# Conditioned transformer block: latent attention, gated linear attention, convolutional feed-forward

A Trainium2 kernel in Tile, and a series of changes to it. Each change is traced through the code, then its result is given.

The kernel normalises and modulates 512 latent and 256 context tokens, projects them into a low-rank attention branch and a gated linear attention branch, merges both, and adds a gated feed-forward part. Most products are computed by `mm3`, which takes each fp32 operand as a high and a low `F32R` part, made by `split`, and accumulates three matmuls in PSUM. Most weights pass through the three `raw` slots and the four `whi`/`wlo` pairs, while longer-lived activations share the 30 slots of `s4`. PSUM holds four single-bank `pb` tiles and two double-bank `p2` tiles; ScalarE and VectorE evacuate them into SBUF. Dependencies between tile accesses order the engines, and a tile takes its slot at its first write and gives it up after its last access.

## The inputs

The reference program's inputs, by name, type and shape:

~~~text
x: float32 [1, 512, 1024]
c: float32 [1, 1024]
ctx: float32 [1, 256, 1024]
c_ctx: float32 [1024]
w_ada: float32 [1, 1024, 6144]
b_ada: float32 [1, 6144]
norm1_g: float32 [1, 1024]
w_in: float32 [1, 1024, 4800]
q_norm_g: float32 [1, 384]
w_uq: float32 [1, 384, 768]
kv_norm_g: float32 [1, 256]
w_ukv: float32 [1, 256, 1024]
gla_w_decay: float32 [1, 2, 16, 512]
gla_b_decay: float32 [1, 2, 512]
gla_norm_g: float32 [1, 128]
w_br_mla: float32 [1, 512, 1024]
w_br_gla: float32 [1, 512, 1024]
w_out: float32 [1, 1024, 1024]
norm2_g: float32 [1, 1024]
w_up: float32 [1, 1024, 5632]
conv_w: float32 [1, 3, 3, 2816]
conv_b: float32 [1, 2816]
w_down: float32 [1, 2816, 1024]
final_g: float32 [1024]
~~~

## The kernel

This version passes the check below. Parts that the changes do not touch are left out, as marked.

~~~python
from contextlib import ExitStack
import numpy as np
import concourse.bass as bass
import concourse.tile as tile
from concourse import mybir
from concourse._compat import with_exitstack
F32 = mybir.dt.float32
F32R = mybir.dt.float32r
I32 = mybir.dt.int32
AF = mybir.ActivationFunctionType
ALU = mybir.AluOpType
AX = mybir.AxisListType
T = 512
C = 256
D = 1024
KT = 8
NH = 8
GH = 4
FF = 2816
NF = FF // 128
EPS = 1e-6
ATT_SCALE = 96.0 ** -0.5
GQ_SCALE = 128.0 ** -0.5
CQ, CKV, CKR, CGQ, CGK, CGV, CGR, CLOW, CGA, CGB = (
    0, 384, 640, 672, 1184, 1696, 2208, 2720, 2752, 3776)
ROWS = [("c", 8), ("c_ctx", 8), ("norm1_g", 8), ("b_ada", 48), ("q_norm_g", 3), ("kv_norm_g", 2),
# ... lines 27 to 32 left out
NROWS = _r
# ... lines 34 to 58 left out
NCONST = 128 * 2 + 64 + 2
@with_exitstack
def block_kernel(ctx: ExitStack, tc: tile.TileContext, p, out):
    nc = tc.nc
    V, A, G, PE, SY = nc.vector, nc.scalar, nc.gpsimd, nc.tensor, nc.sync
    cnt = [0]
    def tl(pool, shape, dt, tag, bufs=None):
        cnt[0] += 1
        kw = {} if bufs is None else {"bufs": bufs}
        return pool.tile(shape, dt, name=f"{tag}_{cnt[0]}", tag=tag, **kw)
    cpool = ctx.enter_context(tc.tile_pool(name="cpool", bufs=1))
    small = ctx.enter_context(tc.tile_pool(name="small", bufs=2))
    s4 = ctx.enter_context(tc.tile_pool(name="s4", bufs=30))
    st = ctx.enter_context(tc.tile_pool(name="st", bufs=4))
    psp = ctx.enter_context(tc.tile_pool(name="psp", bufs=4, space=bass.MemoryType.PSUM))
    A.preload_act_table_set("natural_log_exp_and_others")
    def pb():
        return tl(psp, [128, 512], F32, "pb", 4)
    def p2():
        return tl(psp, [128, 1024], F32, "p2", 2)
    def S4(shape, dt=F32R):
        return tl(s4, shape, dt, "s4")
    def S4f():
        return S4([128, 1024], F32)
    def sm(n, tag, bufs=2):
        return tl(small, [128, n], F32, tag, bufs)
    def raw_tile():
        return tl(st, [128, 1024], F32, "raw", 3)
    def whl():
        return tl(st, [128, 1024], F32R, "whi", 4), tl(st, [128, 1024], F32R, "wlo", 4)
    def f(ap):
        return ap.bitcast(F32)
    def tt(eng, out_, a, b, op):
        eng.tensor_tensor(out=out_, in0=a, in1=b, op=op)
    def sub(eng, out_, a, b):
        eng.tensor_tensor(out=out_, in0=a, in1=b, op=ALU.subtract)
    def split(hi, lo, src, eng=None):
        A.copy(hi, src)
        sub(eng or G, lo, src, f(hi))
    def mm3(o, sh, sl, mh, ml, first, last):
        PE.matmul(o, lhsT=sh, rhs=mh, start=first, stop=False)
        PE.matmul(o, lhsT=sh, rhs=ml, start=False, stop=False)
        PE.matmul(o, lhsT=sl, rhs=mh, start=False, stop=last)
    def mm(o, a, b, first=True, last=True):
        PE.matmul(o, lhsT=a, rhs=b, start=first, stop=last)
    def k3(t_, k, n):
        return t_[:, 0:k * n].rearrange("p (k n) -> p k n", k=k)
    def grp(ap, a):
        return ap.rearrange("p (a b) -> p a b", a=a)
    def rep(ap, a):
        return ap.rearrange("p (a b) -> p a b", a=1).broadcast_to([ap.shape[0], a, ap.shape[1]])
    def each(ap, n):
        return ap.rearrange("p (a b) -> p a b", b=1).broadcast_to([ap.shape[0], ap.shape[1], n])
# ... lines 112 to 139 left out
    def view(name):
        return p[name][0].rearrange("(k p) n -> p k n", p=128)
# ... lines 142 to 144 left out
    def load_cols(w, c0, n=128, k0=0, k1=KT):
        r = raw_tile()
        SY.dma_start(out=k3(r, k1 - k0, n), in_=w[:, k0:k1, c0:c0 + n])
        return r
    def split_w(r, n=1024, eng=None):
        h, l = whl()
        split(h[:, 0:n], l[:, 0:n], r[:, 0:n], eng)
        return h, l
# ... lines 153 to 166 left out
    def cols(name, j, n):
        return pcol[:, ROW0[name] + j:ROW0[name] + j + n]
    def col(name, j):
        return cols(name, j, 1)
    def mod_rows(o, piece):
        for rnd in range(2):
            for g in range(4):
                kt = 2 * g + rnd
                PE.matmul(o[32 * g:32 * g + 32, :], lhsT=cstat[:, kt, :], rhs=piece[:, kt, :],
                          start=(rnd == 0), stop=(rnd == 1))
    def mod_part(c0, acc, tile_):
        for k0 in (0, 4):
            r3 = k3(tile_(), 4, 256)
            SY.dma_start(out=r3, in_=w_ada[:, k0:k0 + 4, c0:c0 + 256])
            for k in range(4):
                c_ = cstat[:, k0 + k, 0:1]
                if k0 + k == 0:
                    V.tensor_scalar(out=acc, in0=r3[:, k, :], scalar1=c_, scalar2=None, op0=ALU.mult)
                else:
                    V.scalar_tensor_tensor(out=acc, in0=r3[:, k, :], scalar=c_, in1=acc, op0=ALU.mult, op1=ALU.add)
        return acc
    def mod_small(acc, dst, add_cols, mul_cols):
        ps = pb()
        for i in range(2):
            mm(ps[:, i:i + 1], acc[:, i * 128:(i + 1) * 128], ones[:, 0:1])
        tt(V, dst, ps[:, 0:2], add_cols, ALU.add)
        if mul_cols is not None:
            tt(V, dst, dst, mul_cols, ALU.mult)
    def mod_bcast(acc, dst):
        ps = pb()
        mm(ps[:, 0:256], ones, acc)
        tt(V, dst, dst, ps[:, 0:256], ALU.add)
    hTh = [S4([128, 2, 512]) for _ in range(4)]
    hTl = [S4([128, 2, 512]) for _ in range(4)]
    cTh = [S4([128, 4, 256]) for _ in range(2)]
    cTl = [S4([128, 4, 256]) for _ in range(2)]
    def lat(kt, a=0, n=512):
        return hTh[kt // 2][:, kt % 2, a:a + n], hTl[kt // 2][:, kt % 2, a:a + n]
    def cxt(kt, a=0, n=256):
        return cTh[kt // 4][:, kt % 4, a:a + n], cTl[kt // 4][:, kt % 4, a:a + n]
    def tok(kt, t):
        return lat(kt, t * 128, 128) if t < 4 else cxt(kt, (t - 4) * 128, 128)
    def proj(w, ps, tokens=lat, n=512):
        wh, wl = k3(w[0], 8, 128), k3(w[1], 8, 128)
        for k in range(KT):
            h_, l_ = tokens(k)
            mm3(ps[:, 0:n], wh[:, k, :], wl[:, k, :], h_, l_, k == 0, k == 7)
    LF = S4([128, 1024])
    lfs = LF[:, 0:768]
    WD = S4([128, 1024])
    wst, smask = WD[:, 0:512], f(WD)[:, 512:1024]
    oT = [None] * 4
    with tc.tile_pool(name="e1", bufs=1) as e1:
        def EK(n=768, dt=F32):
            return tl(e1, [128, n], dt, "kT", 4)
        def EP():
            return tl(e1, [128, 768], F32, "P", 4)
        qtab = tl(e1, [128, 512], F32, "qtab")
        X0 = tl(e1, [128, 512], F32, "X", 1)
        pk, pk2, pw = X0[:, 0:128], X0[:, 128:256], grp(X0[:, 256:512], 2)
        ktab = tl(e1, [128, 512], F32, "pl", 2)
        V.memset(cstat, 0.0)
        G.memset(f(WD), 0.0)
        def load_rows(eng, name, k):
            src = p[name]
            if name == "c_ctx":
                src = src.rearrange("(a b) -> a b", b=128)
            elif name == "gla_b_decay":
                src = src[0].rearrange("x (a b) -> (x a) b", b=128)
            else:
                src = src.rearrange("x (a b) -> (x a) b", b=128)
            r0 = ROW0[name]
            eng.dma_start(out=pk[r0:r0 + k, :] if r0 < NROW1 else pk2[r0 - NROW1:r0 - NROW1 + k, :], in_=src)
        def load_ada(j):
            a_, b_ = S4([128, 8, 128], F32), S4([128, 8, 128], F32)
            SY.dma_start(out=a_, in_=w_ada[:, :, j * 128:j * 128 + 128])
            SY.dma_start(out=b_, in_=w_ada[:, :, 1024 + j * 128:1024 + j * 128 + 128])
            return a_, b_
        kvw = [[S4([128, 4, 256]) for _ in range(2)] for _ in range(2)]
        def load_w(j):
            r = raw_tile()
            SY.dma_start(out=r[:, 0:640], in_=w_in[:, j, CQ:CQ + 640])
            split(kvw[j // 4][0][:, j % 4, :], kvw[j // 4][1][:, j % 4, :], r[:, 384:640])
            return split_w(r, 384)
        def load_x(t):
            x_t = S4([128, 1024], F32)
            src = p["x"][0, t * 128:(t + 1) * 128, :] if t < 4 else p["ctx"][0, (t - 4) * 128:(t - 3) * 128, :]
            SY.dma_start(out=x_t, in_=src)
            return x_t
        for i_, (name, k) in enumerate(ROWS):
            load_rows((A if i_ < 4 else G), name, k)
        SY.dma_start(out=cst, in_=p["consts"][:, 0:NCONST])
        xs = [load_x(t) for t in range(4)]
        junk = tl(e1, [128, 1024], mybir.dt.bfloat16, "ph", 2)
        def normalise(t0, n):
            ss = sm(n, f"ssx{n}")
            for t in range(n):
                A.activation(junk, xs[t0 + t], AF.Square, accum_out=ss[:, t:t + 1])
            r_ = rstd_exp(ss, n, 1.0 / D)
            for t in range(n):
                V.tensor_scalar(out=xs[t0 + t], in0=xs[t0 + t], scalar1=r_[:, t:t + 1], scalar2=None, op0=ALU.mult)
        ps0 = pb()
        PE.transpose(ps0[:, 0:NROW1], pk[0:NROW1, :], ident[0:NROW1, 0:NROW1])
        V.tensor_copy(pcol[:, 0:NROW1], ps0[:, 0:NROW1])
        cc = pcol[:, 0:16]
        se, sc_ = sm(16, "se", 1), sm(16, "sc_", 1)
        A.activation(se, cc, AF.Exp, scale=-1.0)
        V.tensor_scalar(out=se, in0=se, scalar1=1.0, scalar2=None, op0=ALU.add)
        V.reciprocal(sc_, se)
        tt(V, cstat[:, :, 0], cc[:, 0:8], sc_[:, 0:8], ALU.mult)
        tt(V, cstat[:, :, 1], cc[:, 8:16], sc_[:, 8:16], ALU.mult)
        for dst, j in ((b1sc, 8), (b2sc, 32)):
            V.tensor_scalar(out=dst, in0=pcol[:, ROW0["b_ada"] + j:ROW0["b_ada"] + j + 8], scalar1=1.0, scalar2=None,
                            op0=ALU.add)
        shc, scc = tl(small, [128, 8, 2], F32, "shc", 1), tl(small, [128, 8, 2], F32, "scc", 1)
        def modulation(j, ada):
            mp = pb()
            mod_rows(mp[:, 0:128], ada[0])
            mod_rows(mp[:, 128:256], ada[1])
            rows = EP()[:, 0:256]
            V.tensor_copy(rows, mp[:, 0:256])
            mm(mp[:, 256:258], rows[:, 0:128], sel)
            mm(mp[:, 258:260], rows[:, 128:256], sel)
            V.tensor_scalar(out=shc[:, j, :], in0=mp[:, 256:258], scalar1=col("b_ada", j), scalar2=None, op0=ALU.add)
            V.tensor_scalar(out=scc[:, j, :], in0=mp[:, 258:260], scalar1=b1sc[:, j:j + 1], scalar2=col("norm1_g", j),
                            op0=ALU.add, op1=ALU.mult)
        def modulated(j, ctx_):
            n = 2 if ctx_ else 4
            tp = pb()
            for t in range(n):
                PE.transpose(tp[:, t * 128:(t + 1) * 128], xs[4 * ctx_ + t][:, j * 128:(j + 1) * 128], ident)
            ht = EP()
            A.activation(ht[:, 0:128 * n], tp[:, 0:128 * n], AF.Identity, scale=scc[:, j, ctx_:ctx_ + 1],
                         bias=shc[:, j, ctx_:ctx_ + 1])
            h_, l_ = cxt(j) if ctx_ else lat(j)
            V.tensor_copy(h_, ht[:, 0:128 * n])
            sub(G if ctx_ else V, l_, ht[:, 0:128 * n], f(h_))
        def load_misc():
            r = raw_tile()
            r3 = k3(r, 8, 64)
            SY.dma_start(out=r3[:, :, 0:32], in_=w_in[:, :, CKR:CKR + 32])
            SY.dma_start(out=r3[:, :, 32:64], in_=w_in[:, :, CLOW:CLOW + 32])
            mh, ml_ = S4([128, 8, 128]), S4([128, 8, 128])
            src = k3(raw_tile(), 8, 128)
            V.tensor_copy(src[:, :, 0:32], r3[:, :, 0:32])
            sw_o = src[:, :, 32:64].rearrange("p k (a s d) -> p k a s d", a=2, s=2)
            sw_i = r3[:, :, 0:32].rearrange("p k (a s d) -> p k a s d", a=2, s=2)
            lo_o = src[:, :, 64:128].rearrange("p k (x u d) -> p k x u d", x=2, u=2)
            lo_i = r3[:, :, 32:64].rearrange("p k (x d) -> p k x d", x=2)
            for s in range(2):
                V.tensor_copy(sw_o[:, :, :, s, :], sw_i[:, :, :, 1 - s, :])
                V.tensor_copy(lo_o[:, :, :, s, :], lo_i)
            split(mh, ml_, src, V)
            return mh, ml_
        def decay_weights():
            r = raw_tile()
            for d in range(2):
                SY.dma_start(out=r[64 * d:64 * d + 16, 0:512], in_=p["gla_w_decay"][0, d])
            wd2 = S4([128, 2, 512])
            for d in range(2):
                rw = slice(64 * d, 64 * d + 16)
                split(wd2[rw, 0, :], wd2[rw, 1, :], r[rw, 0:512], V)
            for d in range(2):
                rw = slice(64 * d, 64 * d + 16)
                for n in range(3):
                    SY.dma_start(out=f(wst)[64 * d + 16 * n:64 * d + 16 * n + 16, :], in_=f(wd2)[rw, n % 2, :])
        ada = {0: load_ada(0)}
        wj = {0: load_w(0)}
        ada[1] = load_ada(1)
        normalise(0, 2)
        normalise(2, 2)
        modulation(0, ada[0])
        modulated(0, 0)
        accK, accQ, accR = p2(), p2(), pb()
        kb_ = [accK[:, 0:512], accK[:, 512:1024]]
        qb_ = [accQ[:, 0:512], accQ[:, 512:1024], accR]
        modulation(1, ada[1])
        def kv_w(j, k):
            return [kvw[j // 4][i][:, j % 4, k * 128:(k + 1) * 128] for i in range(2)]
        for j in range(8):
            if j + 2 < 8:
                ada[j + 2] = load_ada(j + 2)
            if j + 1 < 8:
                wj[j + 1] = load_w(j + 1)
                modulated(j + 1, 0)
            if j + 2 < 8:
                modulation(j + 2, ada[j + 2])
            if j == 5:
                G.dma_start(out=pw[:, 0, :], in_=p["conv_w"][0].rearrange("a b (c d) -> (a b c) d", d=128)[0:128])
                G.dma_start(out=pw[0:70, 1, :], in_=p["conv_w"][0].rearrange("a b (c d) -> (a b c) d", d=128)[128:198])
                G.dma_start(out=qtab, in_=p["consts"][:, NCONST:NCONST + 512])
                G.dma_start(out=ktab[0:64, :], in_=p["consts"][0:64, NCONST + 512:NCONST + 1024])
                mwh, mwl = load_misc()
            if j == 2:
                xs += [load_x(4), load_x(5)]
            if j == 3:
                normalise(4, 2)
                decay_weights()
            if j >= 4:
                modulated(2 * j - 8, 1)
                modulated(2 * j - 7, 1)
            if j == 6:
                ps1 = pb()
                n2 = NROWS - NROW1
                PE.transpose(ps1[:, 0:n2], pk2[0:n2, :], ident[0:n2, 0:n2])
                V.tensor_copy(pcol[:, NROW1:NROWS], ps1[:, 0:n2])
            h_, l_ = lat(j)
            for k in range(2):
                mm3(kb_[k], *kv_w(j, k), h_, l_, j == 0, j == 7)
            for k in range(3):
                ws = slice(k * 128, (k + 1) * 128)
                mm3(qb_[k], wj[j][0][:, ws], wj[j][1][:, ws], h_, l_, j == 0, j == 7)
        def spread(ps, r_, n):
            for t in range(n):
                mm(ps[:, t * 128:(t + 1) * 128], r_[:, t:t + 1].broadcast_to([128, 128]), ident)
        def squares(banks, n):
            sq = [EK() for _ in banks]
            for s_, b_ in zip(sq, banks):
                A.activation(s_[:, 0:128 * n], b_, AF.Square)
            return sq
        def factors(sq, n, width):
            ss = pb()
            for t in range(n):
                for k, s_ in enumerate(sq):
                    mm(ss[:, t:t + 1], s_[:, t * 128:(t + 1) * 128], ones[:, 0:1], k == 0, k == len(sq) - 1)
            return rstd_exp(ss[:, 0:n], n, 1.0 / width)
        kvLh, kvLl, kvC = S4([128, 2, 512]), S4([128, 2, 512]), S4([128, 4, 256])
        def kvl(k, t=None):
            if t is None:
                return (kvLh[:, k, :], kvLl[:, k, :]), (kvC[:, k, :], kvC[:, 2 + k, :])
            if t < 4:
                return kvLh[:, k, t * 128:(t + 1) * 128], kvLl[:, k, t * 128:(t + 1) * 128]
            a = (t - 4) * 128
            return kvC[:, k, a:a + 128], kvC[:, 2 + k, a:a + 128]
        def kv_norm(banks, rk, n, i):
            rp = pb()
            spread(rp, rk, n)
            rb = EP()
            A.copy(rb[:, 0:128 * n], rp[:, 0:128 * n])
            for k in range(2):
                kn = EP()
                V.scalar_tensor_tensor(out=kn[:, 0:128 * n], in0=banks[k], scalar=col("kv_norm_g", k),
                                       in1=rb[:, 0:128 * n], op0=ALU.mult, op1=ALU.mult)
                split(*kvl(k)[i], kn[:, 0:128 * n], V)
        mps = [None, None]
        def misc(i):
            mps[i] = pb()
            tokens, n = ((lat, 512), (cxt, 256))[i]
            for k in range(KT):
                h_, l_ = tokens(k)
                mm3(mps[i][:, 0:n], mwh[:, k, :], mwl[:, k, :], h_, l_, k == 0, k == 7)
            for d in range(2):
                src = mps[i][64 + 32 * d:96 + 32 * d, 0:n]
                hi = lfs[64 * d:64 * d + 32, 512 * i:512 * i + n]
                A.copy(hi, src)
                sub(V, lfs[64 * d + 32:64 * d + 64, 512 * i:512 * i + n], src, f(hi))
        sqk = squares(kb_, 4)
        accC = pb()
        cb_ = [accC[:, 0:256], accC[:, 256:512]]
        for j in range(8):
            h_, l_ = cxt(j)
            mm3(cb_[0], *kv_w(j, 0), h_, l_, j == 0, False)
            mm3(cb_[1], *kv_w(j, 1), h_, l_, False, j == 7)
        rk = factors(sqk, 4, 256)
        qA, qB, qC = S4([128, 2, 512]), S4([128, 2, 512]), S4([128, 2, 512])
        qch = [qA[:, 0, :], qA[:, 1, :], qC[:, 0, :]]
        qcl = [qB[:, 0, :], qB[:, 1, :], qC[:, 1, :]]
        for k in range(3):
            g_ = col("q_norm_g", k)
            A.activation(qch[k], qb_[k], AF.Copy, scale=g_)
            V.scalar_tensor_tensor(out=qcl[k], in0=qb_[k], scalar=g_, in1=f(qch[k]), op0=ALU.mult, op1=ALU.subtract)
        misc(0)
        kv_norm(kb_, rk, 4, 0)
        sqq = squares(qb_, 4)
        rkc = factors(squares(cb_, 2), 2, 256)
        misc(1)
        rq = factors(sqq, 4, 384)
        rot, rot2 = EP(), EP()
        tt(V, rot[0:32, 0:512], mps[0][0:32, :], ktab[0:32, :], ALU.mult)
        tt(V, rot2[0:32, 0:512], mps[0][32:64, :], ktab[32:64, :], ALU.mult)
        rbq = pb()
        spread(rbq, rq, 4)
        tt(V, qtab, qtab, rbq, ALU.mult)
        tt(V, rot[0:32, 0:512], rot[0:32, 0:512], rot2[0:32, 0:512], ALU.add)
        A.copy(rot[0:32, 512:768], mps[1][0:32, 0:256])
        kTh, kTl = [EK(768, F32R), EK(768, F32R)], [EK(768, F32R), EK(768, F32R)]
        for i in range(2):
            for a in (64, 96):
                A.copy(kTh[i][a:a + 32, :], rot[0:32, :])
                if i == 0:
                    sub(V, kTl[i][a:a + 32, :], rot[0:32, :], f(kTh[0][a:a + 32, :]))
                else:
                    V.tensor_copy(kTl[i][a:a + 32, :], kTl[0][a:a + 32, :])
        kv_norm(cb_, rkc, 2, 1)
        Vh = [S4([128, 2, 512]) for _ in range(3)]
        Vl = [S4([128, 2, 512]) for _ in range(3)]
        wvh, wvl = whl()
        wkh, wkl = whl()
        for k in range(2):
            r = raw_tile()
            SY.dma_start(out=r, in_=w_ukv[:, k, :])
            r4 = r.rearrange("p (h s d) -> p h s d", h=8, s=2)
            for s, (h_, l_) in ((1, (wvh, wvl)), (0, (wkh, wkl))):
                hv, lv = grp(h_[:, k * 512:(k + 1) * 512], 8), grp(l_[:, k * 512:(k + 1) * 512], 8)
                A.copy(hv, r4[:, :, s, :])
                sub(G, lv, r4[:, :, s, :], f(hv))
        def values(t):
            ps = pb()
            for k in range(2):
                sh, sl = kvl(k, t)
                mm3(ps, sh, sl, wvh[:, k * 512:(k + 1) * 512], wvl[:, k * 512:(k + 1) * 512], k == 0, k == 1)
            A.copy(Vh[t // 2][:, t % 2, :], ps)
            sub(V, Vl[t // 2][:, t % 2, :], ps, f(Vh[t // 2][:, t % 2, :]))
        for t in range(2):
            values(t)
        for t in range(2, 6):
            values(t)
        tp = pb()
        PE.transpose(tp[:, 0:128], pw[:, 0, :], ident)
        PE.transpose(tp[:, 128:198], pw[0:70, 1, :], ident[0:70, 0:70])
        V.tensor_copy(cwT, tp[:, 0:198])
        wqh, wql = [], []
        for k in range(3):
            r = raw_tile()
            SY.dma_start(out=r[:, 0:768], in_=w_uq[:, k, :])
            r3 = grp(r[:, 0:768], 8)
            h_, l_ = whl()
            h3, l3 = grp(h_, 8), grp(l_, 8)
            A.copy(h3[:, :, 0:96], r3)
            sub(G, l3[:, :, 0:96], r3, f(h3[:, :, 0:96]))
            for z in (h3, l3):
                src = f(z)[:, :, 64:96].rearrange("p h (a s d) -> p h a s d", a=2, s=2)
                dst = z[:, :, 96:128].rearrange("p h (a s d) -> p h a s d", a=2, s=2)
                for s in range(2):
                    V.tensor_copy(dst[:, :, :, s, :], src[:, :, :, 1 - s, :])
            wqh.append(h3)
            wql.append(l3)
        kps = [None]
        def prep_q(h):
            qp = pb()
            for k in range(3):
                mm3(qp, wqh[k][:, h, :], wql[k][:, h, :], qch[k], qcl[k], k == 0, k == 2)
            X = tl(e1, [128, 512], F32, "X", 1)
            tt(V, X, qp, qtab, ALU.mult)
            q2 = S4([128, 2, 512])
            split(q2[:, 0, :], q2[:, 1, :], X)
            return q2
        def prep_k(h):
            i, pr = h % 2, h // 2
            if i == 0:
                kp = p2()
                for (a, b, n) in ((0, 512, 0), (512, 768, 1)):
                    for k in range(2):
                        ws = slice(k * 512 + pr * 128, k * 512 + (pr + 1) * 128)
                        mh, ml = kvl(k)[n]
                        mm3(kp[:, a:b], wkh[:, ws], wkl[:, ws], mh, ml, k == 0, k == 1)
                kps[0] = kp
            A.copy(kTh[i][0:64, :], kps[0][64 * i:64 * i + 64, 0:768])
            sub(V, kTl[i][0:64, :], kps[0][64 * i:64 * i + 64, 0:768], f(kTh[i][0:64, :]))
        def softmax(h, q2):
            i = h % 2
            P = []
            for n in range(4):
                cs = slice(n * 128, (n + 1) * 128)
                sp = p2()
                for (a, b) in ((0, 512), (512, 768)):
                    mm3(sp[:, a:b], q2[:, 0, cs], q2[:, 1, cs], kTh[i][:, a:b], kTl[i][:, a:b], True, True)
                mx, rs = sm(1, "mx", 4), sm(1, "rs", 4)
                V.tensor_reduce(out=mx, in_=sp[:, 0:768], op=ALU.max, axis=AX.X, negate=True)
                pt = EP()
                A.activation(pt, sp[:, 0:768], AF.Exp, bias=mx, accum_out=rs)
                V.reciprocal(rs, rs)
# ... lines 539 to 541 left out
        def attend(h, P):
            i, pr = h % 2, h // 2
            po = pb()
            vs = slice(pr * 128, (pr + 1) * 128)
            for half in range(2):
                for kk in range(3):
                    tp = pb()
                    for m in range(2):
                        for n in range(2):
                            PE.transpose(tp[:, m * 256 + n * 128:m * 256 + (n + 1) * 128],
                                         P[2 * half + n][:, (2 * kk + m) * 128:(2 * kk + m + 1) * 128], ident)
                    ph, pl = tl(e1, [128, 512], F32R, "ph", 2), tl(e1, [128, 512], F32R, "pl", 2)
                    A.copy(ph, tp)
                    sub(V, pl, tp, f(ph))
                    for m in range(2):
                        kt = 2 * kk + m
                        mm3(po[:, half * 256:(half + 1) * 256], Vh[kk][:, m, vs], Vl[kk][:, m, vs],
                            ph[:, m * 256:(m + 1) * 256], pl[:, m * 256:(m + 1) * 256], kt == 0, kt == 5)
            if i == 0:
                oT[pr] = S4([128, 2, 512])
            rw = slice(64 * i, 64 * i + 64)
            A.copy(oT[pr][rw, 0, :], po[rw, :])
            sub(V, oT[pr][rw, 1, :], po[rw, :], f(oT[pr][rw, 0, :]))
        q2 = prep_q(0)
        prep_k(0)
        for h in range(NH):
            P = softmax(h, q2)
# ... lines 569 to 591 left out
    with tc.tile_pool(name="egl", bufs=1) as eg:
# ... lines 593 to 595 left out
        def E2(tag, n, bufs):
            return tl(eg, [128, 2, n], F32, tag, bufs)
        def w2():
            return tl(eg, [128, 512], F32, "w2", 2)
# ... lines 600 to 648 left out
        def g8(t_):
            return t_.rearrange("p d (a b) -> p (d a) b", a=4)
        def apply(kq, dec):
            gk, gq = kq
            T1, T2, C1, C2, ml = dec
            Qp, Qi = S4([128, 2, 512], F32), S4([128, 2, 512], F32)
            tt(G, C1, rep(gk[:, 512:768], 2), C1, ALU.mult)
            tt(V, Qp, rep(gq, 2), T1, ALU.mult)
            tt(V, T2, rep(gk[:, 0:512], 2), T2, ALU.mult)
            tt(V, g8(T1), g8(T2), each(ml[:, 2, :], 128), ALU.mult)
            tt(V, g8(Qi), g8(Qp), each(ml[:, 0, :], 128), ALU.mult)
            return Qp, Qi
        ORDER = ([0, 1, 2, 3], [3, 2, 1, 0])
        def vh(h, t):
            return glav[t // 2][:, t % 2, h * 128:(h + 1) * 128]
# ... lines 664 to 692 left out
        def output(h, dec, Q, St):
            K = dec[1]
# ... lines 695 to 697 left out
            for t in range(4):
# ... lines 699 to 702 left out
                mm(xp[64:128, c1], K[:, 1, c1], Qp[:, 1, c1])
                ys = slice(t * 64, t * 64 + 64)
                mm(yp[0:64, ys], K[:, 0, c0], Qp[:, 0, c0])
                mm(yp[64:128, ys], K[:, 0, c1], Qp[:, 0, c1])
            Am = w2()
            tt(V, grp(Am, 4), grp(xp, 4), rep(twice_diag, 4), ALU.mult)
            for hf in range(2):
                rw = slice(64 * hf, 64 * hf + 64)
                V.copy_predicated(grp(Am, 4)[rw, :, rw], below.bitcast(I32).rearrange("p (a b) -> p a b", a=1)[rw]
                                  .broadcast_to([64, 4, 64]), grp(yp[rw, :], 4))
            op = pb()
            for t in range(4):
                cs = slice(t * 128, (t + 1) * 128)
                mm(op[:, cs], Qi[:, 0, cs], St[:, 0, t, :], True, False)
                mm(op[:, cs], Qi[:, 1, cs], St[:, 1, t, :], False, False)
                mm(op[:, cs], Am[:, cs], vh(h, t), False, True)
            on = w2()
            A.activation(on, op, AF.Square)
            so = sm(4, "so")
            V.tensor_reduce(out=so, in_=grp(on, 4), op=ALU.add, axis=AX.X)
            ro = rstd_exp(so, 4, 1.0 / 128)
            tt(V, grp(on, 4), grp(op, 4), each(ro, 128), ALU.mult)
            return on
        def sigmoid(dst, ps):
            A.activation(dst, ps, AF.Exp, scale=-1.0)
            A.activation(dst, dst, AF.Ln, bias=1.0)
            A.activation(dst, dst, AF.Exp, scale=-1.0)
        def gate_out(h, on):
# ... lines 731 to 737 left out
            for t in range(4):
                cs = slice(t * 128, (t + 1) * 128)
                PE.transpose(tp[:, cs], on[:, cs], ident)
            V.scalar_tensor_tensor(out=gr, in0=tp, scalar=col("gla_norm_g", 0), in1=gr, op0=ALU.mult, op1=ALU.mult)
            yT[h] = S4([128, 2, 512])
            split(yT[h][:, 0, :], yT[h][:, 1, :], gr, V)
        def merge_mla(j):
            wga = split_w(load_cols(w_in, CGA + j * 128))
# ... lines 746 to 751 left out
            for k in range(4):
                mm3(bm, k3(wbm[0], 4, 128)[:, k, :], k3(wbm[1], 4, 128)[:, k, :], oT[k][:, 0, :], oT[k][:, 1, :], k == 0,
                    k == 3)
            if j % 2 == 0:
                m1[j // 2] = S4([128, 2, 512], F32)
            tt(V, m1[j // 2][:, j % 2, :], bm, sg, ALU.mult)
        dec = decay(0)
        kq = proj_kq(0)
        Q = apply(kq, dec)
        for h in range(GH):
# ... lines 762 to 767 left out
            if h + 1 < GH:
                dec = ndec
                Q = apply(kq, dec)
            part = mod_part(2048 + h * 256, tl(eg, [128, 256], F32, "mp", 1), S4f)
            for j in (2 * h, 2 * h + 1):
                merge_mla(j)
            mod_bcast(part, gt1[:, h * 256:(h + 1) * 256])
    emf = ctx.enter_context(tc.tile_pool(name="emf", bufs=1))
    x2 = [tl(emf, [128, 1024], F32, f"x2{t}") for t in range(4)]
    for t in range(4):
        SY.dma_start(out=x2[t], in_=p["x"][0, t * 128:(t + 1) * 128, :])
    mg = [None] * 8
    wo = []
    def load_wo(k):
        r = raw_tile()
        SY.dma_start(out=r, in_=w_out[:, k, :])
        h_, l_ = S4([128, 1024]), S4([128, 1024])
        split(h_, l_, r, V if k in (5, 7) else G)
        wo.append((h_, l_))
    with tc.tile_pool(name="emg", bufs=1) as em_:
        for j in range(8):
            part = mod_part(3072 + j * 256, tl(em_, [128, 256], F32, "mp", 2),
                            lambda: tl(em_, [128, 1024], F32, "xn", 2))
            wgb = split_w(load_cols(w_in, CGB + j * 128))
            gb = pb()
            proj(wgb, gb)
            wbg = split_w(load_cols(w_brg, j * 128, k1=4), 512)
            bg = pb()
            for k in range(4):
                mm3(bg, k3(wbg[0], 4, 128)[:, k, :], k3(wbg[1], 4, 128)[:, k, :], yT[k][:, 0, :], yT[k][:, 1, :], k == 0,
                    k == 3)
            sg = tl(em_, [128, 512], F32, "sg", 2)
            A.activation(sg, gb, AF.Sigmoid)
            tt(V, sg, bg, sg, ALU.mult)
            tt(V, sg, sg, m1[j // 2][:, j % 2, :], ALU.add)
            mg[j] = S4([128, 2, 512])
            split(mg[j][:, 0, :], mg[j][:, 1, :], sg, V)
            if j in (2, 4, 5, 6):
                load_wo(len(wo))
            if j < 4:
                mod_small(part, modsh2[:, 2 * j:2 * j + 2], cols("b_ada", 24 + 2 * j, 2), None)
            else:
                j2 = 2 * j - 8
                mod_small(part, modsc2[:, j2:j2 + 2], b2sc[:, j2:j2 + 2], cols("norm2_g", j2, 2))
        for k in range(4, 8):
            load_wo(k)
        h2h = [S4([128, 2, 512]) for _ in range(4)]
        h2l = [S4([128, 2, 512]) for _ in range(4)]
        for t in range(4):
            cs = slice(t * 128, (t + 1) * 128)
            mp = p2()
            for k in range(8):
                for half in range(2):
                    hs = slice(half * 512, (half + 1) * 512)
                    mm3(mp[:, hs], mg[k][:, 0, cs], mg[k][:, 1, cs], wo[k][0][:, hs], wo[k][1][:, hs], k == 0, k == 7)
            xn = tl(em_, [128, 1024], F32, "xn", 2)
            for half in range(2):
                hs = slice(half * 512, (half + 1) * 512)
                tt(V, xn[:, hs], mp[:, hs], gt1[:, hs], ALU.mult)
                tt(V, x2[t][:, hs], x2[t][:, hs], xn[:, hs], ALU.add)
            s2 = sm(1, "s2")
            A.activation(xn, x2[t], AF.Square, accum_out=s2)
            r2 = rstd(s2, 1, 1.0 / D)
            V.tensor_scalar(out=xn, in0=x2[t], scalar1=r2, scalar2=None, op0=ALU.mult)
            for kk in range(2):
                tp = pb()
                for k in range(4):
                    PE.transpose(tp[:, k * 128:(k + 1) * 128], xn[:, (4 * kk + k) * 128:(4 * kk + k + 1) * 128], ident)
                ht = tl(em_, [128, 4, 128], F32, "ht2", 2)
                for k in range(4):
                    kt = 4 * kk + k
                    V.tensor_scalar(out=ht[:, k, :], in0=tp[:, k * 128:(k + 1) * 128], scalar1=modsc2[:, kt:kt + 1],
                                    scalar2=modsh2[:, kt:kt + 1], op0=ALU.mult, op1=ALU.add)
                for k in range(2):
                    split(h2h[2 * kk + k][:, :, cs], h2l[2 * kk + k][:, :, cs], ht[:, 2 * k:2 * k + 2, :], V)
    with tc.tile_pool(name="eff", bufs=1) as ef:
        fg = tl(ef, [128, 1024], F32, "fg")
# ... lines 845 to 848 left out
        def up_weights(i):
            return split_w(load_cols(w_up, FF + i * 128)), split_w(load_cols(w_up, i * 128))
        def up_mm(w, ps, a, b):
            for w_, p_ in zip(w, ps):
                wh, wl = k3(w_[0], 8, 128), k3(w_[1], 8, 128)
                for k in range(KT):
                    mm3(p_[:, a:b], wh[:, k, :], wl[:, k, :], h2h[k // 2][:, k % 2, a:b], h2l[k // 2][:, k % 2, a:b],
                        k == 0, k == 7)
        def up_out(i, ps):
            gp, vp = ps
            ac = tl(ef, [128, 512], F32, "ac", 2)
            def cw(dy, dx):
                n = ((dy + 1) * 3 + dx + 1) * NF + i
                return cwT[:, n:n + 1]
# ... lines 863 to 874 left out
            tt(V, ac, vp, ac, ALU.mult)
            hd = S4([128, 2, 512])
            split(hd[:, 0, :], hd[:, 1, :], ac, V)
            hid.append(hd)
# ... lines 879 to 902 left out
        def down(k, t, half, w):
            cs, hs = slice(t * 128, (t + 1) * 128), slice(half * 512, (half + 1) * 512)
            mm3(acc[t][half], hid[k][:, 0, cs], hid[k][:, 1, cs], w[0][:, hs], w[1][:, hs], k == 0, k == NF - 1)
        def down_weights(k):
            r = raw_tile()
            SY.dma_start(out=r, in_=w_down[:, k, :])
            return split_w(r)
        NL = 4
# ... lines 911 to 934 left out
TC_KW = {"schedule_with_timeline_sim": True}
_INS = ["x", "c", "ctx", "c_ctx", "w_ada", "b_ada", "norm1_g", "w_in", "q_norm_g", "w_uq", "kv_norm_g", "w_ukv",
        "gla_w_decay", "gla_b_decay", "gla_norm_g", "w_br_mla", "w_br_gla", "w_out", "norm2_g", "w_up", "conv_w",
        "conv_b", "w_down", "final_g"]
def kernel(**inputs):
# ... lines 940 to 943 left out
    for name in _INS + ["consts"]:
        a = _constants() if name == "consts" else np.ascontiguousarray(inputs[name])
        arrays[f"in_{name}_dram"] = a
        args[name] = nc.dram_tensor(f"in_{name}_dram", a.shape, mybir.dt.from_np(a.dtype), kind="ExternalInput").ap()
    out = nc.dram_tensor("out_0_dram", (1, T, D), F32, kind="ExternalOutput").ap()
# ... lines 949 to 953 left out
~~~

## The check

Each version is built for the chip and then run in the instruction-level simulator with its race detector on. The run must end, and the outputs must be finite and agree with the reference within bounds. A version can fail by a data race (a PSUM bank conflict among them), a semaphore race, a deadlock, NaN or inf, wrong values, a read of memory that it has not written, or a refusal by the build. The simulator fills memory that was never written with NaN and refuses most reads of bytes that still belong to an earlier tile. Tile gives a tile its slot at its first write; tiles of one tag take their slots in the order in which the code first writes them, while other ready work may be reordered; a deadlock over slots is found when the kernel is built.

## Change 1, to the kernel above

~~~diff
--- before.py
+++ after.py
@@ -318,18 +318,6 @@
                 V.tensor_copy(lo_o[:, :, :, s, :], lo_i)
             split(mh, ml_, src, V)
             return mh, ml_
-        def decay_weights():
-            r = raw_tile()
-            for d in range(2):
-                SY.dma_start(out=r[64 * d:64 * d + 16, 0:512], in_=p["gla_w_decay"][0, d])
-            wd2 = S4([128, 2, 512])
-            for d in range(2):
-                rw = slice(64 * d, 64 * d + 16)
-                split(wd2[rw, 0, :], wd2[rw, 1, :], r[rw, 0:512], V)
-            for d in range(2):
-                rw = slice(64 * d, 64 * d + 16)
-                for n in range(3):
-                    SY.dma_start(out=f(wst)[64 * d + 16 * n:64 * d + 16 * n + 16, :], in_=f(wd2)[rw, n % 2, :])
         ada = {0: load_ada(0)}
         wj = {0: load_w(0)}
         ada[1] = load_ada(1)
@@ -356,20 +344,8 @@
                 G.dma_start(out=pw[0:70, 1, :], in_=p["conv_w"][0].rearrange("a b (c d) -> (a b c) d", d=128)[128:198])
                 G.dma_start(out=qtab, in_=p["consts"][:, NCONST:NCONST + 512])
                 G.dma_start(out=ktab[0:64, :], in_=p["consts"][0:64, NCONST + 512:NCONST + 1024])
+                xs += [load_x(4), load_x(5)]
                 mwh, mwl = load_misc()
-            if j == 2:
-                xs += [load_x(4), load_x(5)]
-            if j == 3:
-                normalise(4, 2)
-                decay_weights()
-            if j >= 4:
-                modulated(2 * j - 8, 1)
-                modulated(2 * j - 7, 1)
-            if j == 6:
-                ps1 = pb()
-                n2 = NROWS - NROW1
-                PE.transpose(ps1[:, 0:n2], pk2[0:n2, :], ident[0:n2, 0:n2])
-                V.tensor_copy(pcol[:, NROW1:NROWS], ps1[:, 0:n2])
             h_, l_ = lat(j)
             for k in range(2):
                 mm3(kb_[k], *kv_w(j, k), h_, l_, j == 0, j == 7)
@@ -421,12 +397,12 @@
                 A.copy(hi, src)
                 sub(V, lfs[64 * d + 32:64 * d + 64, 512 * i:512 * i + n], src, f(hi))
         sqk = squares(kb_, 4)
-        accC = pb()
-        cb_ = [accC[:, 0:256], accC[:, 256:512]]
-        for j in range(8):
-            h_, l_ = cxt(j)
-            mm3(cb_[0], *kv_w(j, 0), h_, l_, j == 0, False)
-            mm3(cb_[1], *kv_w(j, 1), h_, l_, False, j == 7)
+        normalise(4, 2)
+        ps1 = pb()
+        n2 = NROWS - NROW1
+        PE.transpose(ps1[:, 0:n2], pk2[0:n2, :], ident[0:n2, 0:n2])
+        V.tensor_copy(pcol[:, NROW1:NROWS], ps1[:, 0:n2])
+        misc(0)
         rk = factors(sqk, 4, 256)
         qA, qB, qC = S4([128, 2, 512]), S4([128, 2, 512]), S4([128, 2, 512])
         qch = [qA[:, 0, :], qA[:, 1, :], qC[:, 0, :]]
@@ -435,29 +411,29 @@
             g_ = col("q_norm_g", k)
             A.activation(qch[k], qb_[k], AF.Copy, scale=g_)
             V.scalar_tensor_tensor(out=qcl[k], in0=qb_[k], scalar=g_, in1=f(qch[k]), op0=ALU.mult, op1=ALU.subtract)
-        misc(0)
+        for j in range(2):
+            modulated(j, 1)
         kv_norm(kb_, rk, 4, 0)
+        for j in range(2, 8):
+            modulated(j, 1)
         sqq = squares(qb_, 4)
+        accC = pb()
+        cb_ = [accC[:, 0:256], accC[:, 256:512]]
+        for j in range(8):
+            h_, l_ = cxt(j)
+            mm3(cb_[0], *kv_w(j, 0), h_, l_, j == 0, False)
+            mm3(cb_[1], *kv_w(j, 1), h_, l_, False, j == 7)
+        rq = factors(sqq, 4, 384)
+        misc(1)
         rkc = factors(squares(cb_, 2), 2, 256)
-        misc(1)
-        rq = factors(sqq, 4, 384)
+        rbq = pb()
+        spread(rbq, rq, 4)
+        tt(V, qtab, qtab, rbq, ALU.mult)
         rot, rot2 = EP(), EP()
         tt(V, rot[0:32, 0:512], mps[0][0:32, :], ktab[0:32, :], ALU.mult)
         tt(V, rot2[0:32, 0:512], mps[0][32:64, :], ktab[32:64, :], ALU.mult)
-        rbq = pb()
-        spread(rbq, rq, 4)
-        tt(V, qtab, qtab, rbq, ALU.mult)
         tt(V, rot[0:32, 0:512], rot[0:32, 0:512], rot2[0:32, 0:512], ALU.add)
         A.copy(rot[0:32, 512:768], mps[1][0:32, 0:256])
-        kTh, kTl = [EK(768, F32R), EK(768, F32R)], [EK(768, F32R), EK(768, F32R)]
-        for i in range(2):
-            for a in (64, 96):
-                A.copy(kTh[i][a:a + 32, :], rot[0:32, :])
-                if i == 0:
-                    sub(V, kTl[i][a:a + 32, :], rot[0:32, :], f(kTh[0][a:a + 32, :]))
-                else:
-                    V.tensor_copy(kTl[i][a:a + 32, :], kTl[0][a:a + 32, :])
-        kv_norm(cb_, rkc, 2, 1)
         Vh = [S4([128, 2, 512]) for _ in range(3)]
         Vl = [S4([128, 2, 512]) for _ in range(3)]
         wvh, wvl = whl()
@@ -479,8 +455,26 @@
             sub(V, Vl[t // 2][:, t % 2, :], ps, f(Vh[t // 2][:, t % 2, :]))
         for t in range(2):
             values(t)
+        kv_norm(cb_, rkc, 2, 1)
+        kTh, kTl = [EK(768, F32R), EK(768, F32R)], [EK(768, F32R), EK(768, F32R)]
+        for i in range(2):
+            for a in (64, 96):
+                A.copy(kTh[i][a:a + 32, :], rot[0:32, :])
+                if i == 0:
+                    sub(V, kTl[i][a:a + 32, :], rot[0:32, :], f(kTh[0][a:a + 32, :]))
+                else:
+                    V.tensor_copy(kTl[i][a:a + 32, :], kTl[0][a:a + 32, :])
         for t in range(2, 6):
             values(t)
+        r = raw_tile()
+        for d in range(2):
+            G.dma_start(out=r[64 * d:64 * d + 16, 0:512], in_=p["gla_w_decay"][0, d])
+        wd2 = S4([128, 2, 512])
+        for d in range(2):
+            rw = slice(64 * d, 64 * d + 16)
+            split(wd2[rw, 0, :], wd2[rw, 1, :], r[rw, 0:512], V)
+            for n in range(3):
+                G.dma_start(out=wst[64 * d + 16 * n:64 * d + 16 * n + 16, :], in_=wd2[rw, n % 2, :])
         tp = pb()
         PE.transpose(tp[:, 0:128], pw[:, 0, :], ident)
         PE.transpose(tp[:, 128:198], pw[0:70, 1, :], ident[0:70, 0:70])
@@ -786,8 +780,7 @@
         wo.append((h_, l_))
     with tc.tile_pool(name="emg", bufs=1) as em_:
         for j in range(8):
-            part = mod_part(3072 + j * 256, tl(em_, [128, 256], F32, "mp", 2),
-                            lambda: tl(em_, [128, 1024], F32, "xn", 2))
+            part = mod_part(3072 + j * 256, tl(em_, [128, 256], F32, "mp", 2), raw_tile)
             wgb = split_w(load_cols(w_in, CGB + j * 128))
             gb = pb()
             proj(wgb, gb)
~~~

The change moves the context loads, `normalise(4, 2)`, the context `modulated` calls, the second `pcol` transpose and the `wst` load later, reorders the work around them, and makes the `mod_part` call under the `emg` pool use `raw_tile`. Two things are to be checked: whether `s4` has a slot for each tile in the new order of first writes, and whether `accR`, `mps` and `accC` leave `pb` banks for what follows.

`s4` has 30 slots. In code order the loop peaks at 21, at `load_misc` with `j == 5`: `WD`, `xs[0]` to `xs[5]`, four `kvw`, eight `hTh`/`hTl` and the two `load_misc` tiles. `modulated(7, 0)` ends four `xs`, leaving 17. `LF` in `misc(0)` makes 18, `qA` to `qC` 21, the first `cTh`/`cTl` pair 23, `kvLh` and `kvLl` 25, the second pair 27. The last context `modulated` ends two `xs`, the `cb_` matmuls end `kvw`, and `misc(1)` ends the `load_misc` tiles: 19. Six `Vh`/`Vl`, `kvC` and `wd2` return it to 27, so each first write finds a slot.

`pb` has four banks. `accR`, `mps[0]` and one short tile (`ss`, `tp` or `rp`) make three until `sqq` ends `accR`. Then `accC`, `mps[0]`, `mps[1]` and the `ss` of `rkc` make exactly four; that `ss` ends before `rbq` needs its bank. The products into `rot` and `rot2` and the copy into `rot` end both `mps` before `values` needs banks.

Each `raw_tile` in `mod_part` ends with its four VectorE instructions.

Verdict: it passes the check.

Result: the version passed the check.

## Change 2, on top of change 1

~~~diff
--- before.py
+++ after.py
@@ -356,7 +356,7 @@
             for t in range(n):
                 mm(ps[:, t * 128:(t + 1) * 128], r_[:, t:t + 1].broadcast_to([128, 128]), ident)
         def squares(banks, n):
-            sq = [EK() for _ in banks]
+            sq = [EP() for _ in banks]
             for s_, b_ in zip(sq, banks):
                 A.activation(s_[:, 0:128 * n], b_, AF.Square)
             return sq
~~~

The change makes `squares` take its tiles from the `P` tag through `EP()` instead of the `kT` tag through `EK()`. Two things are to be checked: whether `factors(sqk, 4, 256)` can free its `P` slots before the `modulated` and `kv_norm` tiles need them, and whether `factors(sqq, 4, 384)` can free its three before `squares(cb_, 2)`, `rot` and `rot2` need theirs.

`P` has four slots of [128, 768] fp32, the shape and type that `EK()` gave. `sqk` takes two. Their only readers are the matmuls of `rk = factors(sqk, 4, 256)`, whose `ss` needs one `pb` bank; `accR` and `mps[0]` hold two of four, so it has one. In code order these matmuls precede `modulated(0, 1)`, hence both slots return before the `ht` tiles, one at a time, and before the three tiles of `kv_norm(kb_, rk, 4, 0)`.

`sqq` takes three slots. `rq = factors(sqq, 4, 384)` precedes `squares(cb_, 2)`, and its `ss` finds `pb` holding only `mps[0]` and `accC`, because `sqq` was the last reader of `accR`. Its matmuls depend on no square of `cb_`, so the three slots return. The two squares of `cb_` leave two slots for `rot` and `rot2`, and end with `rkc`.

The add ends `rot2`, after which `rot` and the three tiles of `kv_norm(cb_, rkc, 2, 1)` fill exactly four. Tag `kT` now serves only the four `kTh` and `kTl` tiles, which fit its four slots.

Verdict: it passes the check.

Result: the version passed the check.

## Change 3, to the kernel above

~~~diff
--- before.py
+++ after.py
@@ -380,7 +380,7 @@
             for t in range(n):
                 mm(ps[:, t * 128:(t + 1) * 128], r_[:, t:t + 1].broadcast_to([128, 128]), ident)
         def squares(banks, n):
-            sq = [EK() for _ in banks]
+            sq = [EP() for _ in banks]
             for s_, b_ in zip(sq, banks):
                 A.activation(s_[:, 0:128 * n], b_, AF.Square)
             return sq
~~~

The change makes `squares` take its tiles from the `P` tag through `EP()` instead of the `kT` tag through `EK()`. Two things are to be checked: whether the four `P` slots can serve `sqq`, `squares(cb_, 2)`, `rot` and `rot2` in that order of first writes, and whether `mps[0]` can release its `pb` bank in time for `factors(sqq, 4, 384)`.

`P` has four slots. `rb` and two `kn` of `kv_norm(kb_, rk, 4, 0)` end with its splits; the next first writes are three squares of `qb_`, two of `cb_`, then `rot` and `rot2`. The three and the first square of `cb_` fill the tag. The second square of `cb_` needs a fifth slot, and `rot` stands behind it. The squares of `qb_` end only with `rq = factors(sqq, 4, 384)`.

`pb` has four banks, and `accR` is free after `sqq`. `accC` waits for `kv_norm(cb_, rkc, 2, 1)`. `mps[0]` waits for the products into `rot` and `rot2`. The `ss` of `rkc` takes a bank at its first matmul, which reads only the first square of `cb_`. `mps[1]` takes the fourth, until `A.copy(rot[0:32, 512:768], ...)`. The `ss` of `rq` needs a fifth.

The circle closes: the second square waits for `sqq`, `sqq` for the `ss` of `rq`, and that for a bank. `accC` and the `ss` of `rkc` wait for the second square; both `mps` wait for `rot`, queued behind it. None of these can move, so the build finds a deadlock.

Verdict: it deadlocks.

Result: the version deadlocked.

~~~text
DeadlockException: Deadlock detected!
Tile whi_222_1093 (needed by I-1095, InstTensorCopy from kernel.py::495) is waiting for a slot of tag 'whi' of pool 'st' (bufs=4); all of that tag's slots are held by whi_202_997, whi_204_999, whi_216_1073, whi_219_1083.
Tile raw_551_2657 (needed by I-2658, InstDMACopy from kernel.py::578) is waiting for a slot of tag 'raw' of pool 'st' (bufs=3); all of that tag's slots are held by raw_221_1091, raw_539_2489, raw_542_2495.
Tile P_175_886 (needed by I-888, InstActivation from kernel.py::385) is waiting for a slot of tag 'P' of pool 'e1' (bufs=4); all of that tag's slots are held by P_171_879, P_172_880, P_173_881, P_174_885.
[cut]
~~~
